# Value projection phase: weight blocks and modulation rows prefetched explicitly, stores moved to the GpSimd DMA queue, Pool added to the manual schedule

A Trainium2 kernel in Tile, reviewed for correctness before it was run.

## The reference

~~~python
import math
import jax, jax.numpy as jnp
from jax import lax
import numpy as np
D_MODEL = 2048
BATCH = 1
SEQ = 512
DEPTH = 1
CTX_LEN = 256
GRID_W = 64
HEAD_DIM = 128
DA_HEADS = 8
DA_HALF = HEAD_DIM // 2
MLA_HEADS = 8
MLA_NOPE = 128
MLA_ROPE = 64
MLA_V = 128
Q_RANK = 384
KV_RANK = 256
ROPE_DIM = 64
ROPE_BASE = 10000.0
D_FF = 5632
CONV_W = 3
N_MOD = 6
EPS = 1e-6
Q_BLOCK = 128
DA_WIDTH = DA_HEADS * HEAD_DIM
MLA_WIDTH = MLA_HEADS * MLA_V
MIX_WIDTH = DA_WIDTH + MLA_WIDTH
MLA_QK = MLA_NOPE + MLA_ROPE
IN_WIDTH = 3 * DA_WIDTH + Q_RANK + KV_RANK + MLA_ROPE
DA_SCALE = 1.0 / math.sqrt(DA_HALF)
MLA_SCALE = 1.0 / math.sqrt(MLA_QK)
kernel_name = "hybrid_diffattn_mla_convffn_dit_layer"
def _rmsnorm(x, w):
    xf = x.astype(jnp.float32)
    y = xf * lax.rsqrt(jnp.mean(xf * xf, axis=-1, keepdims=True) + EPS)
    return y.astype(x.dtype) * w
def _modulate(h, shift, scale):
    return h * (1.0 + scale) + shift
def _axial_rope_tables(n_tokens):
    rows = n_tokens // GRID_W
    row = jnp.broadcast_to(jnp.arange(rows)[:, None], (rows, GRID_W)).reshape(-1).astype(jnp.float32)
    col = jnp.broadcast_to(jnp.arange(GRID_W)[None, :], (rows, GRID_W)).reshape(-1).astype(jnp.float32)
    nf = ROPE_DIM // 4
    inv = ROPE_BASE ** (-jnp.arange(nf, dtype=jnp.float32) / nf)
    ang_r = row[:, None] * inv
    ang_c = col[:, None] * inv
    return (jnp.cos(ang_r), jnp.sin(ang_r), jnp.cos(ang_c), jnp.sin(ang_c))
def _rot(x, cos, sin):
    cos = cos.astype(x.dtype)
    sin = sin.astype(x.dtype)
    x1, x2 = jnp.split(x, 2, axis=-1)
    return jnp.concatenate([x1 * cos - x2 * sin, x2 * cos + x1 * sin], axis=-1)
def _axial_rope(x, tabs):
    cos_r, sin_r, cos_c, sin_c = tabs
    xr, xc = jnp.split(x, 2, axis=-1)
    return jnp.concatenate([_rot(xr, cos_r, sin_r), _rot(xc, cos_c, sin_c)], axis=-1)
def _mixer_inputs(h, tabs, w_in, q_norm_w, kv_norm_w, w_uq, w_ukv):
    B, T, _ = h.shape
    p = h @ w_in
    o1, o2, o3 = DA_WIDTH, 2 * DA_WIDTH, 3 * DA_WIDTH
    o4 = o3 + Q_RANK
    o5 = o4 + KV_RANK
    def heads(a, n):
        return a.reshape(B, T, n, -1).transpose(0, 2, 1, 3)
    q_da = heads(p[..., :o1], DA_HEADS)
    k_da = heads(p[..., o1:o2], DA_HEADS)
    v_da = heads(p[..., o2:o3], DA_HEADS)
    c_q = _rmsnorm(p[..., o3:o4], q_norm_w)
    c_kv = _rmsnorm(p[..., o4:o5], kv_norm_w)
    k_rope = p[..., o5:][:, None]
    q_mla = heads(c_q @ w_uq, MLA_HEADS)
    kv = heads(c_kv @ w_ukv, MLA_HEADS)
    q_nope, q_rope = q_mla[..., :MLA_NOPE], q_mla[..., MLA_NOPE:]
    k_nope, v_mla = kv[..., :MLA_NOPE], kv[..., MLA_NOPE:]
    if tabs is not None:
        q_da = jnp.concatenate([_axial_rope(q_da[..., :DA_HALF], tabs), _axial_rope(q_da[..., DA_HALF:], tabs)], -1)
        k_da = jnp.concatenate([_axial_rope(k_da[..., :DA_HALF], tabs), _axial_rope(k_da[..., DA_HALF:], tabs)], -1)
        q_rope = _axial_rope(q_rope, tabs)
        k_rope = _axial_rope(k_rope, tabs)
    q_mla = jnp.concatenate([q_nope, q_rope], axis=-1)
    k_mla = jnp.concatenate([k_nope, jnp.broadcast_to(k_rope, (B, MLA_HEADS, T, MLA_ROPE))], axis=-1)
    return q_da, k_da, v_da, q_mla, k_mla, v_mla
def _diff_attend(q, k, v, lam):
    q1, q2 = jnp.split(q, 2, axis=-1)
    k1, k2 = jnp.split(k, 2, axis=-1)
    s1 = jnp.einsum('bhqd,bhkd->bhqk', q1, k1).astype(jnp.float32) * DA_SCALE
    s2 = jnp.einsum('bhqd,bhkd->bhqk', q2, k2).astype(jnp.float32) * DA_SCALE
    w = jax.nn.softmax(s1, axis=-1) - lam * jax.nn.softmax(s2, axis=-1)
    return jnp.einsum('bhqk,bhkd->bhqd', w.astype(v.dtype), v)
def _softmax_attend(q, k, v, scale):
    s = jnp.einsum('bhqd,bhkd->bhqk', q, k).astype(jnp.float32) * scale
    p = jax.nn.softmax(s, axis=-1)
    return jnp.einsum('bhqk,bhkd->bhqd', p.astype(v.dtype), v)
def _sweep(block_fn, q):
    B, H, S, d = q.shape
    nb = S // Q_BLOCK
    qb = q.reshape(B, H, nb, Q_BLOCK, d).transpose(2, 0, 1, 3, 4)
    out = lax.map(block_fn, qb)
    return out.transpose(1, 2, 0, 3, 4).reshape(B, H, S, out.shape[-1])
def _merge_heads(o_da, o_mla, subln_w, lambda_init):
    o_da = _rmsnorm(o_da, subln_w) * (1.0 - lambda_init)
    B, _, T, _ = o_da.shape
    o_da = o_da.transpose(0, 2, 1, 3).reshape(B, T, DA_WIDTH)
    o_mla = o_mla.transpose(0, 2, 1, 3).reshape(B, T, MLA_WIDTH)
    return jnp.concatenate([o_da, o_mla], axis=-1)
def _conv_ffn(h, w_up, conv_w, conv_b, w_down):
    g, u = jnp.split(h @ w_up, 2, axis=-1)
    T = g.shape[1]
    pad = CONV_W // 2
    gp = jnp.pad(g, ((0, 0), (pad, pad), (0, 0)))
    g = sum(gp[:, j:j + T] * conv_w[j] for j in range(CONV_W)) + conv_b
    return (jax.nn.silu(g) * u) @ w_down
def setup_inputs(seed: int = 0) -> dict:
    key = jax.random.key(seed)
    ks = jax.random.split(key, 24)
    f32 = jnp.float32
    def nrm(k, shape, fan_in, gain=1.0):
        return (gain * fan_in ** -0.5) * jax.random.normal(k, shape, f32)
    def gain(k, shape):
        return 1.0 + 0.05 * jax.random.normal(k, shape, f32)
    L = DEPTH
    return {
        "x": jax.random.normal(ks[0], (BATCH, SEQ, D_MODEL), f32),
        "c": jax.random.normal(ks[1], (BATCH, D_MODEL), f32),
        "ctx": jax.random.normal(ks[2], (BATCH, CTX_LEN, D_MODEL), f32),
        "c_ctx": jax.random.normal(ks[3], (D_MODEL,), f32),
        "w_ada": nrm(ks[4], (L, D_MODEL, N_MOD * D_MODEL), D_MODEL, 0.5),
        "b_ada": 0.02 * jax.random.normal(ks[5], (L, N_MOD * D_MODEL), f32),
        "norm1_w": gain(ks[6], (L, D_MODEL)),
        "w_in": nrm(ks[7], (L, D_MODEL, IN_WIDTH), D_MODEL),
        "q_norm_w": gain(ks[8], (L, Q_RANK)),
        "kv_norm_w": gain(ks[9], (L, KV_RANK)),
        "w_uq": nrm(ks[10], (L, Q_RANK, MLA_HEADS * MLA_QK), Q_RANK),
        "w_ukv": nrm(ks[11], (L, KV_RANK, MLA_HEADS * (MLA_NOPE + MLA_V)), KV_RANK),
        "lambda_q1": 0.1 * jax.random.normal(ks[12], (L, DA_HALF), f32),
        "lambda_k1": 0.1 * jax.random.normal(ks[13], (L, DA_HALF), f32),
        "lambda_q2": 0.1 * jax.random.normal(ks[14], (L, DA_HALF), f32),
        "lambda_k2": 0.1 * jax.random.normal(ks[15], (L, DA_HALF), f32),
        "subln_w": gain(ks[16], (L, HEAD_DIM)),
        "w_o": nrm(ks[17], (L, MIX_WIDTH, D_MODEL), MIX_WIDTH),
        "norm2_w": gain(ks[18], (L, D_MODEL)),
        "w_up": nrm(ks[19], (L, D_MODEL, 2 * D_FF), D_MODEL),
        "conv_w": nrm(ks[20], (L, CONV_W, D_FF), CONV_W),
        "conv_b": 0.02 * jax.random.normal(ks[21], (L, D_FF), f32),
        "w_down": nrm(ks[22], (L, D_FF, D_MODEL), D_FF),
        "final_w": gain(ks[23], (D_MODEL,)),
    }
def reference(x, c, ctx, c_ctx, w_ada, b_ada, norm1_w, w_in, q_norm_w, kv_norm_w, w_uq, w_ukv,
              lambda_q1, lambda_k1, lambda_q2, lambda_k2, subln_w, w_o, norm2_w, w_up,
              conv_w, conv_b, w_down, final_w):
    B, S, D = x.shape
    tabs = _axial_rope_tables(S)
    xc = jnp.broadcast_to(ctx, ctx.shape)
    sc_ = jax.nn.silu(c)
    scc = jax.nn.silu(c_ctx)
    for l in range(DEPTH):
        mod_x = (sc_ @ w_ada[l] + b_ada[l])[:, None, :]
        mod_c = (scc @ w_ada[l] + b_ada[l])[None, None, :]
        sh1, s1, g1, sh2, s2, g2 = jnp.split(mod_x, N_MOD, axis=-1)
        sh1c, s1c, g1c, sh2c, s2c, g2c = jnp.split(mod_c, N_MOD, axis=-1)
        lambda_init = 0.8 - 0.6 * math.exp(-0.3 * l)
        lam = (jnp.exp(jnp.sum(lambda_q1[l].astype(jnp.float32) * lambda_k1[l].astype(jnp.float32)))
               - jnp.exp(jnp.sum(lambda_q2[l].astype(jnp.float32) * lambda_k2[l].astype(jnp.float32)))
               + lambda_init)
        proj = (w_in[l], q_norm_w[l], kv_norm_w[l], w_uq[l], w_ukv[l])
        h = _modulate(_rmsnorm(x, norm1_w[l]), sh1, s1)
        hc = _modulate(_rmsnorm(xc, norm1_w[l]), sh1c, s1c)
        q_da, k_da, v_da, q_mla, k_mla, v_mla = _mixer_inputs(h, tabs, *proj)
        qc_da, kc_da, vc_da, qc_mla, kc_mla, vc_mla = _mixer_inputs(hc, None, *proj)
        k_da_all = jnp.concatenate([kc_da, k_da], axis=2)
        v_da_all = jnp.concatenate([vc_da, v_da], axis=2)
        k_mla_all = jnp.concatenate([kc_mla, k_mla], axis=2)
        v_mla_all = jnp.concatenate([vc_mla, v_mla], axis=2)
        o_da = _sweep(lambda qb: _diff_attend(qb, k_da_all, v_da_all, lam), q_da)
        o_mla = _sweep(lambda qb: _softmax_attend(qb, k_mla_all, v_mla_all, MLA_SCALE), q_mla)
        x = x + g1 * (_merge_heads(o_da, o_mla, subln_w[l], lambda_init) @ w_o[l])
        h2 = _modulate(_rmsnorm(x, norm2_w[l]), sh2, s2)
        x = x + g2 * _conv_ffn(h2, w_up[l], conv_w[l], conv_b[l], w_down[l])
        if l < DEPTH - 1:
            oc_da = _diff_attend(qc_da, kc_da, vc_da, lam)
            oc_mla = _softmax_attend(qc_mla, kc_mla, vc_mla, MLA_SCALE)
            xc = xc + g1c * (_merge_heads(oc_da, oc_mla, subln_w[l], lambda_init) @ w_o[l])
            hc2 = _modulate(_rmsnorm(xc, norm2_w[l]), sh2c, s2c)
            xc = xc + g2c * _conv_ffn(hc2, w_up[l], conv_w[l], conv_b[l], w_down[l])
    return _rmsnorm(x, final_w)
_drawn_inputs = setup_inputs
def setup_inputs(seed=0):
    import zlib
    import numpy as np
    out = dict(_drawn_inputs(seed))
    spreads = {}
    factors = {'norm1_w': 8.0,
     'q_norm_w': 8.0,
     'kv_norm_w': 8.0,
     'w_uq': 3.329,
     'lambda_q1': 7.862,
     'lambda_k1': 3.184,
     'lambda_q2': 64.0,
     'lambda_k2': 7.039,
     'subln_w': 6.104,
     'norm2_w': 3.615,
     'conv_b': 8.0}
    for name, (base, spread) in spreads.items():
        noise = np.random.default_rng([zlib.crc32(name.encode()), seed]).standard_normal(out[name].shape)
        drawn = base * np.exp(spread * noise) if base else spread * noise
        out[name] = __import__('jax').numpy.asarray(drawn.astype(out[name].dtype))
    for name, factor in factors.items():
        out[name] = (out[name] * factor).astype(out[name].dtype)
    return out
~~~

## The kernel before

This version passed the check below.

Parts that the change does not touch are left out, as marked.

~~~python
import math
from contextlib import ExitStack
import concourse.bass as bass
import concourse.tile as tile
from concourse import mybir
from concourse.masks import make_identity
from concourse._compat import with_exitstack
F32 = mybir.dt.float32
F32R = mybir.dt.float32r
BF16 = mybir.dt.bfloat16
AF = mybir.ActivationFunctionType
ALU = mybir.AluOpType
AX = mybir.AxisListType
PSUM = bass.MemoryType.PSUM
P = 128
D = 2048
KT = D // P
T = 512
C = 256
TT = T + C
GRID_W = 64
NH = 8
QR, KVR = 384, 256
DFF = 5632
NFT = DFF // P
EPS = 1e-6
LAMBDA_INIT = 0.2
DA_SCALE = 1.0 / math.sqrt(64)
MLA_SCALE = 1.0 / math.sqrt(192)
NKEY = TT // P
NQT = T // P
FC = 4
NFC = NFT // FC
DOWN_AFTER = (7, 8, 10, 11, 13, 14, 16, 17)
XS = 2
_SMALL = [("b_ada", 96), ("n1", 16), ("n2", 16), ("fw", 16), ("qn", 3), ("kvn", 2), ("sub", 1),
          ("cw", 3 * NFT), ("cb", NFT), ("lam", 256), ("cc", 2 * KT)]
OFF = {}
# ... lines 39 to 42 left out
NSMALL = _o
# ... lines 44 to 57 left out
PLAN = {
# ... lines 59 to 77 left out
class Flow:
    LAGS = {"PE": 0.2, "ACT": 0.14, "DVE": 0.14, "POOL": 0.1, "SP": 6.0, "X": 0.0}
# ... lines 80 to 173 left out
def layer_kernel(ctx: ExitStack, tc: tile.TileContext, small, rope, c_row, cc_row, x_t, ctx_t, ada, ada_k,
# ... lines 175 to 177 left out
    cst = ctx.enter_context(tc.tile_pool(name="cst", bufs=1))
    dram = ctx.enter_context(tc.tile_pool(name="dram", bufs=1, space=bass.MemoryType.DRAM))
    ps_s = tc.alloc_tile_pool(name="ps_s", bufs=2, space=PSUM)
    ps_b = tc.alloc_tile_pool(name="ps_b", bufs=4, space=PSUM)
# ... lines 182 to 185 left out
    def s_tile():
        return ps_s.tile([P, 1024], F32, tag="s", name=nm("s"))
    nb = [4]
    def b_tile(tag="b", bufs=None):
        return ps_b.tile([P, 512], F32, tag=tag, name=nm(tag), bufs=bufs or nb[0])
    def split(dst_h, dst_l, src, scale=None):
        if scale is None:
            sc.copy(dst_h, src)
# ... lines 194 to 198 left out
    def wload(src):
        raw = wp.tile([P, 1024], F32, tag="wr", name=nm("wr"), bufs=3)
        nc.sync.dma_start(raw, src)
        return raw
    def wsplit(raw):
        hi, lo = (wp.tile([P, 1024], F32R, tag=g, name=nm(g), bufs=3) for g in ("wh", "wl"))
        split(hi, lo, raw)
        return hi, lo
    def rotary_block(src):
        raw, w = wload(src), wp.tile([P, 1024], F32R, tag="wh", name=nm("wh"), bufs=3)
# ... lines 209 to 214 left out
    def split_tiles(pool, tags, shape, bufs, src, scale=None):
        hl = [pool.tile(shape, F32R, tag=g, name=nm(g), bufs=bufs) for g in tags]
# ... lines 217 to 223 left out
    sm = ctx.enter_context(tc.tile_pool(name="sm", bufs=1))
    sm.tile([P, 56], F32, name="edge")
    rim = ctx.enter_context(tc.tile_pool(name="rim", bufs=1, side="right"))
    rim.tile([P, 120], F32, name="rim")
    rp = tc.alloc_tile_pool(name="rp", bufs=1, side="right")
    ropet = rp.tile([P, 2, T], F32, name="ropet")
    smt = cst.tile([P, NSMALL], F32, name="smt")
    nc.sync.dma_start(smt, small)
    def col(name, j=0):
        o = OFF[name] + j
        return smt[:, o:o + 1]
    ident = cst.tile([P, P], F32, name="ident")
    make_identity(nc, ident)
    onesr = cst.tile([P, P], F32R, name="ones32")
    ones32 = onesr.bitcast(F32)
    ve.memset(ones32, 1.0)
    epst = cst.tile([P, 1], F32, name="epst")
    ve.memset(epst, EPS)
    modx = cst.tile([P, 96], F32, name="modx")
    modc = cst.tile([P, 16], F32, name="modc")
    a1 = cst.tile([P, 2 * KT], F32, name="a1")
    b1 = cst.tile([P, KT], F32, name="b1")
    a2 = cst.tile([P, KT], F32, name="a2")
    neglam = cst.tile([P, 1], F32, name="neglam")
    subs = cst.tile([P, 1], F32, name="subs")
    silu_c = dram.tile([1, D], F32, name="silu_c")
    q0_d = dram.tile([2, P, T], F32, name="q0_d")
    cq_d = [dram.tile([2, P, T], F32, name=f"cq_d{i}") for i in range(3)]
    ckv_d = [dram.tile([2, P, TT], F32, name=f"ckv_d{i}") for i in range(2)]
    x1_d = [dram.tile([P, T], F32, name=f"x1_d{i}") for i in range(KT)]
    o_d = [dram.tile([P, T], F32, name=f"o_d{h}") for h in range(NH)]
    kr_d = dram.tile([2, P, TT], F32, name="kr_d")
    k_d = [dram.tile([2, P, TT], F32, name=f"k_d{h}") for h in range(NH)]
    v_d = [dram.tile([4, P, 2, NKEY, P], F32, name=f"v_d{i}") for i in range(2)]
# ... lines 258 to 263 left out
    def exp_ln_tables():
        tc.keep_in_program_order(sc.preload_act_table_set("natural_log_exp_and_others"))
    def rstd(out, ssq, dim, t1, t2):
        sc.activation(out, ssq, AF.Ln, bias=epst, scale=1.0 / dim)
        sc.activation(out, out, AF.Exp, scale=-0.5)
# ... lines 269 to 272 left out
    def gemv(pool, j, srcs, bufs=2):
        w = pool.tile([P, D], F32, tag="ada", name=nm("ada"), bufs=bufs)
        nc.sync.dma_start(w, ada[j])
        for i, (vec, dst) in enumerate(srcs):
            junk = w if i == len(srcs) - 1 else pool.tile([P, D], BF16, tag="junk", name=nm("junk"), bufs=1)
            ve.tensor_tensor_reduce(out=junk, in0=w, in1=vec, op0=ALU.mult, op1=ALU.add, scale=1.0,
                                    scalar=col("b_ada", j), accum_out=dst[:, j:j + 1])
    ap_ = tc.alloc_tile_pool(name="ap", bufs=32, side="right")
    def a2k(dt=F32):
        return ap_.tile([P, 512], dt, tag="a2k", name=nm("a2k"))
    hcp = tc.alloc_tile_pool(name="hcp", bufs=17, side="right")
    def c2k(dt=F32):
        return hcp.tile([P, 512], dt, tag="c2k", name=nm("c2k"))
    st = tc.alloc_tile_pool(name="st", bufs=1, reuse_waits="tile")
    for i in range(4):
        st.tile([P, 4, 2 * P], F32, tag="adak", name=nm("adak"), bufs=4)
    st.tile([P, 640], F32, tag="wr", name=nm("wr"), bufs=2)
    st.tile([P, D], F32, tag="ada", name=nm("ada"), bufs=3)
    cb = st.tile([P, D], F32, name="cb")
    ccb = st.tile([P, D], F32, name="ccb")
    cpad = st.tile([P, KT, 32], F32, name="cpad")
    gp.memset(cpad, 0.0)
    sel = sm.tile([P, 2], F32, name="sel")
# ... lines 296 to 299 left out
    lt = cst.tile([P, 64], F32, name="lt")
    ls = cst.tile([P, 2], F32, name="ls")
# ... lines 302 to 309 left out
    TURNED = (5, 10)
    xs, cs, hx, hc = [], [], [], []
    at_x, at_c = [], []
    def load(t, kb, fn, w, lag=2.4):
        step("SP", kb / 365.0, t, fn, w=w, lag=lag)
    flow.part = "l"
# ... lines 316 to 349 left out
    def h_tile():
        return st.tile([P, TT], F32, tag="h", name=nm("h"), bufs=h_ring)
    ssq = buf(s_tile, "s", 2)
    sqs = buf(h_tile, "h", h_ring)
    LAST = (KT - 2, KT - 1)
# ... lines 355 to 371 left out
    rinv = st.tile([P, TT], F32, name="rinv")
# ... lines 373 to 393 left out
    def modulation_loads(u):
        t = T0 + PER * 2 * u
        ws = []
        for kt in (2 * u, 2 * u + 1):
            w = buf(lambda: st.tile([P, D], F32, tag="ada", name=nm("ada"), bufs=3), "ada", 3)
# ... lines 399 to 402 left out
        for j in range(4):
            w = buf(lambda: st.tile([P, 4, 2 * P], F32, tag="adak", name=nm("adak"), bufs=4), "adak", 4)
# ... lines 405 to 407 left out
        for kt in (2 * u, 2 * u + 1):
            raw = buf(lambda: st.tile([P, 640], F32, tag="wr", name=nm("wr"), bufs=2), "wr", 2)
            flow.part = f"lw{kt}"
            load(T0 + PER * kt - 12.5 if kt else 17.4, 345, lambda kt=kt, raw=raw: nc.sync.dma_start(raw(), w_g0[kt]), [raw])
            hi, lo = (buf(lambda g=g: st.tile([P, 640], F32R, tag=g, name=nm(g), bufs=3), g, 3) for g in ("wh", "wl"))
# ... lines 413 to 418 left out
    def scales(u, ws):
        flow.part = f"a{u}"
        t = T0 + PER * 2 * u - 10
        row = buf(lambda: st.tile([P, 2 * P], F32, tag="row", name=nm("row"), bufs=1), "row", 1)
# ... lines 423 to 433 left out
        for i in range(2):
            kt = 2 * u + i
            at_a[kt] = buf(lambda: None)
            step("DVE", 0.2, t + 6, lambda i=i, kt=kt: ve.tensor_scalar(
                out=a1[:, 2 * kt:2 * kt + 2], in0=acc()[:, 2 * i:2 * i + 2], scalar1=b1[:, kt:kt + 1],
                scalar2=col("n1", kt), op0=ALU.add, op1=ALU.mult), r=[acc], w=[at_a[kt]])
    def turned_shift(kt):
        w = rows[kt]
        flow.part = f"t{kt}"
        t = T0 + PER * kt - 14
        row = buf(lambda: st.tile([P, 2 * P], F32, tag="rowt", name=nm("row"), bufs=1), "rowt", 1)
        for hf in range(2):
            wt = buf(lambda: st.tile([P, 8, P], F32, tag="wt", name=nm("wt"), bufs=1), "wt", 1)
# ... lines 447 to 465 left out
        for i in range(2):
            at_b[i][kt] = b = buf(lambda: None)
            step("DVE", 0.14, t + 8.5, lambda i=i: ve.tensor_scalar(
                out=(modx, modc)[i][:, kt:kt + 1], in0=acc()[:, i:i + 1], scalar1=col("b_ada", kt), scalar2=None,
                op0=ALU.add), r=[acc], w=[b])
    def shift(kt):
        if kt in TURNED:
            turned_shift(kt)
            return
        w = rows[kt]
        t = T0 + PER * kt - 10
        for i in range(2):
            at_b[i][kt] = b = buf(lambda: None)
            d, vec = (modx, modc)[i][:, kt:kt + 1], (cb, ccb)[i]
            def dot(d=d, vec=vec):
                junk = st.tile([P, D], BF16, tag="junk", name=nm("junk"), bufs=1)
                ve.tensor_tensor_reduce(out=junk, in0=w(), in1=vec, op0=ALU.mult, op1=ALU.add, scale=1.0,
                                        scalar=col("b_ada", kt), accum_out=d)
            flow.part = f"{'dp'[i]}{kt}"
            step("DVE", 2.31, t + 2.6 * i, dot, r=[w, *wide[i]], w=[b], lag=0.2)
    def features(kt):
# ... lines 487 to 495 left out
        for i, (src, cut, c, hl, g) in enumerate(((at_x[kt], slice(0, T), slice(0, T), xh, 1.0),
                                                  (at_c[kt // 2], o, slice(T, TT), [mine] * 2, 0.6))):
            b, th = (modx, modc)[i][:, kt:kt + 1], buf(lambda: None)
            outs = ((slice(0, T),) * 2, (slice(0, C), slice(C, 2 * C)))[i]
            step("DVE", 0.665 * g, t - 4.0 + 1.2 * i, lambda h=h, c=c, src=src, cut=cut, i=i: ve.scalar_tensor_tensor(
# ... lines 501 to 525 left out
    g0s = [buf(s_tile, "s", 2) for _ in range(2)]
    g0b = [buf(b_tile, "b", 4) for _ in range(3)]
    lat_bufs = [g0s[0], g0s[0], g0s[1], g0s[1], g0b[0]]
    ctx_bufs = g0b[1:]
# ... lines 530 to 540 left out
    flow.part = "l"
    load(T0 + 30, 200, lambda: nc.sync.dma_start(ropet, rope), [buf(lambda: None)])
    step("SP", 0.4, T0 + 20, lambda: nc.sync.dma_start(silu_c, cb[0:1]), r=wide[0])
    with tc.manual_schedule(engines={mybir.EngineType.PE, mybir.EngineType.Activation, mybir.EngineType.DVE,
                                     mybir.EngineType.SP, mybir.EngineType.Pool}):
        flow.run({"PE": 1.0, "ACT": 3.8, "DVE": 5.0, "POOL": 2.0, "SP": 1.0, "X": 0.0})
    ve.tensor_tensor(neglam, ls[:, 1:2], ls[:, 0:1], op=ALU.subtract)
    ve.tensor_scalar(out=neglam, in0=neglam, scalar1=-LAMBDA_INIT, scalar2=None, op0=ALU.add)
    lat0, ctx0 = [lat0(f) for f in range(5)], [ctx0(f) for f in range(4)]
    st.release()
    wp = ctx.enter_context(tc.tile_pool(name="wp", bufs=3, reuse_waits="tile"))
    feats = list(range(7)) + [14, 15, 16]
    wsrc = iter([(w_f[f, hf], f == 6) for f in feats for hf in range(2)] + [(w_v[half, kb], False) for half in range(2) for kb in range(8)]
                + [(w_f[7 + h, hf], False) for h in range(7) for hf in range(2)])
    wready = []
    def ahead(count):
        while len(wready) < count:
            src, rotary = next(wsrc, (None, False))
            if src is None:
                return
            wready.append(rotary_block(src) if rotary else wblock(src))
    def next_block():
        ahead(1)
        return wready.pop(0)
    first = [wload(next(wsrc)[0]) for _ in range(2)]
    kv = tc.alloc_tile_pool(name="kv", bufs=1, reuse_waits="tile")
    kvs = tc.alloc_tile_pool(name="kvs", bufs=2, reuse_waits="tile")
    cb = kv.tile([P, D], F32, name="cb1")
    nc.sync.dma_start(cb, silu_c.to_broadcast([P, D]))
    zero_d = dram.tile([64, TT], F32, name="zero_d")
    z = kv.tile([P, TT], F32, tag="lt", name=nm("z"), bufs=3)[:64]
    gp.memset(z, 0.0)
    gp.dma_start(zero_d, z)
    gv = iter([64 + i for i in range(16)] + [48 + i for i in range(16)] + [32 + i for i in range(16)])
    def next_gemv(pool, count):
        for _ in range(count):
            j = next(gv, None)
            if j is not None:
                gemv(pool, j, [(cb, modx)])
    lo, hi = slice(0, 64), slice(64, 128)
    def rtmp():
        return kv.tile([P, T], F32, tag="rt", name=nm("rt"), bufs=2)
    def halves_sum(co):
        t = kv.tile([P, C], F32, tag="ct", name=nm("ct"), bufs=2)
# ... lines 585 to 587 left out
    def keys(dst, lat, co):
        k = rtmp()
        apply_rope(k, lat, rtmp)
        kh, kl = (kvs.tile([P, TT], F32R, tag=g, name=nm(g)) for g in ("kh", "kl"))
        split(kh[:, :T], kl[:, :T], k)
        split(kh[:, T:], kl[:, T:], co)
        put(dst, (kh, kl))
    def put(dst, hl):
        for i in range(2):
            nc.sync.dma_start(dst[i], hl[i].bitcast(F32))
    def stacked_queries(pool, q, scale, bufs=2):
        qs = [pool.tile([P, T], F32R, tag=f"qs{i}", name=nm("qs"), bufs=bufs) for i in range(2)]
        for i, (r, o) in enumerate(((lo, hi), (hi, lo))):
            sc.mul(qs[i][r], q[r], scale)
            ve.scalar_tensor_tensor(out=qs[i][o], in0=q[r], scalar=scale, in1=qs[i][r].bitcast(F32),
                                    op0=ALU.mult, op1=ALU.subtract)
        return qs
    def latent_norm(tiles, squares, s, width, dim, wname, dst):
        total = squares[0][:, :width]
        root = []
        def add():
            for q in squares[1:]:
                ve.tensor_tensor(total, total, q[:, :width], op=ALU.add)
            for c0, c1 in [(0, T)] if width == T else [(0, T), (T, width)]:
                pe.matmul(s[:, c0:c1], ones32, total[:, c0:c1], start=True, stop=True)
        def roots():
            r, t1, t2 = (kv.tile([P, TT], F32, tag=g, name=nm(g), bufs=1)[:, :width] for g in ("nr", "n1", "nq"))
            rstd(r, s[:, :width], dim, t1, t2)
            root.append(r)
        def scaled(i, t):
            ve.scalar_tensor_tensor(out=t, in0=t, scalar=col(wname, i), in1=root[0], op0=ALU.mult, op1=ALU.mult)
            hl = [kvs.tile([P, TT], F32R, tag=g, name=nm(g))[:, :width] for g in ("kh", "kl")]
            split(hl[0], hl[1], t)
            put(dst[i], hl)
        return [add, roots] + [lambda i=i, t=t: scaled(i, t) for i, t in enumerate(tiles)]
    for g in ("rt", "rt", "qs0", "qs1"):
        kv.tile([P, T], F32R if g[0] == "q" else F32, tag=g, name=nm(g[:2]), bufs=2 if g == "rt" else 1)
    sq = [kv.tile([P, TT], F32, tag=g, name=nm("nq"), bufs=1) for g in ("nq", "nr")]
    ckv = [kv.tile([P, TT], F32, tag="lt", name=nm("ckv"), bufs=3) for _ in range(2)]
    with tc.manual_schedule(engines={mybir.EngineType.PE, mybir.EngineType.Activation, mybir.EngineType.DVE}):
        wready.append(wsplit(first[0]))
        for q, t, lat in zip(sq, ckv, lat0):
            sc.square(q[:, :T], lat)
            sc.copy(t[:, :T], lat)
        keys(k_d[0], lat0[2], ctx0[2])
        for q, t, co in zip(sq, ckv, ctx0):
            sc.square(q[:, T:], co)
            ve.tensor_copy(t[:, T:], co)
        wready.append(wsplit(first[1]))
        keys(k_d[1], lat0[3], ctx0[3])
        q = rtmp()
        apply_rope(q, lat0[4], rtmp)
        put(q0_d, stacked_queries(kv, q, DA_SCALE, 1))
    def feature(lat, co):
        for hf in range(2):
            wh, wl = next_block()
            ws = [(hf * 8 + j, wh[:, j * P:(j + 1) * P], wl[:, j * P:(j + 1) * P]) for j in range(8)]
            def latent():
                for kt, *w in ws:
# ... lines 647 to 650 left out
            def narrow():
                for kt, _, w in ws:
                    pe.matmul(co[:, :C], w, hc[kt][0], start=False, stop=kt == KT - 1, skip_group_check=True)
            for part in (latent, wide, narrow)[::-1 if hf else 1] if co is not None else (latent,):
                part()
        ahead(2)
    def rotary_feature(lat, co):
        for hf in range(2):
            w, _ = next_block()
            for j in range(8):
                kt = hf * 8 + j
                for out, mv in ((lat, hx[kt][0]), (lat, hx[kt][1]), (co, hcb[kt])):
                    pe.matmul(out, w[:, j * P:(j + 1) * P], mv, start=kt == 0 and mv is not hx[kt][1],
                              stop=kt == KT - 1 and mv is not hx[kt][0])
        ahead(2)
    def parts_sum(src, t):
        sc.copy(t[lo], src[hi])
# ... lines 668 to 670 left out
    for f in range(7):
        lat, co = b_tile(), s_tile()[:, :T]
        if f < 6:
            feature(lat, co)
            keys(k_d[f + 2], lat, halves_sum(co))
            if f == 0:
                for part in latent_norm(ckv, sq, s_tile(), TT, KVR, "kvn", ckv_d):
                    part()
        else:
            rotary_feature(lat, co)
            lat = parts_sum(lat, kv.tile([P, T], F32, tag="qs0", name=nm("lt"), bufs=1))
            keys(kr_d, lat, parts_sum(halves_sum(co), kv.tile([P, C], F32, tag="ct", name=nm("ct"), bufs=2)))
        next_gemv(kv, 3 if f < 6 else 2)
    cq, sq = [], []
    for i in range(3):
        lat = b_tile()
        feature(lat, None)
        sq.append(kv.tile([P, TT], F32, tag=("nq", "nr", "n1")[i], name=nm("nq"), bufs=1))
        sc.square(sq[i][:, :T], lat)
        t = kv.tile([P, TT], F32, tag="lt", name=nm("cq"), bufs=3)[:, :T]
        sc.copy(t, lat)
        cq.append(t)
        next_gemv(kv, 2)
    queries = latent_norm(cq, sq, b_tile(), T, QR, "qn", cq_d)
    def values(half, vo):
        for kb in range(8):
            wh, wl = next_block()
            ahead(2)
            for j in range(2):
                kt = kb * 2 + j
                w = (wh[:, j * 512:(j + 1) * 512], wl[:, j * 512:(j + 1) * 512])
                order = (2, 3, 4, 5, 0, 1) if half and kt == KT - 1 else range(NKEY)
                for t in order:
                    src, o = (hx[kt], t * P) if t < 4 else (hc[kt], (t - 4) * P)
                    mm3(vo[t], (src[0][:, o:o + P], src[1][:, o:o + P]), w, kt == 0, kt == KT - 1)
            if not half and kb == 0:
                queries.pop(0)()
            next_gemv(kv, ((2, 2, 2, 2, 2, 1, 1, 0), (2, 2, 2, 2, 1, 1, 0, 0))[half][kb])
            if queries and kb:
                queries.pop(0)()
        return order
    with tc.manual_schedule(engines={mybir.EngineType.PE, mybir.EngineType.Activation, mybir.EngineType.DVE,
                                     mybir.EngineType.SP}):
        for half in range(2):
            s0, s1, b0, b1_ = s_tile(), s_tile(), b_tile(), b_tile()
            vo = [s0[:, :512], s0[:, 512:], s1[:, :512], s1[:, 512:]]
            vo = [b0, b1_, *vo] if half else [*vo, b0, b1_]
            order = values(half, vo)
            if not half:
                kvs.release()
                kvs = tc.alloc_tile_pool(name="kv2", bufs=6, reuse_waits="tile")
            homes = [(kvs, "v", 6)] * 6 + [(kv, g, 1) for g in ("nq", "nr", "n1")] + [(kvs, "v", 6)] * 3
            for t in order:
                hl = []
                for _ in range(2):
                    pool, g, bufs = homes.pop(0)
                    hl.append(pool.tile([P, 4, P], F32R, tag=g, name=nm(g), bufs=bufs))
                split(*hl, vo[t].rearrange("p (h d) -> p h d", h=4))
                for i, g in enumerate(hl):
                    (nc.sync, gp)[half].dma_start(v_d[half][:, :, i, t].rearrange("h p d -> p h d"), g.bitcast(F32))
    kvs.release()
    kv.release()
    hcp.release()
    ps_b.release()
    ps_b = tc.alloc_tile_pool(name="ps_a", bufs=1, space=PSUM, reuse_waits="tile")
    flow = Flow(PLAN)
    step, buf = flow.step, flow.buf
    def fetch(t, src, cols, lag=6.0):
        raw = buf(lambda: wp.tile([P, 1024], F32, tag="wr", name=nm("wr"), bufs=3), "wr", 3)
        def load():
            o = 0
            for part in src:
                nc.sync.dma_start(raw()[:, o:o + part.shape[1]], part)
                o += part.shape[1]
        step("SP", 0.5 * len(src), t - 16, load, w=[raw], lag=lag)
        return raw
    def block(t, *src):
        cols = sum(p.shape[1] for p in src)
        raw = fetch(t, src, cols)
        hi = buf(lambda: wp.tile([P, 1024], F32R, tag="wh", name=nm("wh"), bufs=3), "wh", 3)
        lo = buf(lambda: wp.tile([P, 1024], F32R, tag="wl", name=nm("wl"), bufs=3), "wl", 3)
# ... lines 752 to 756 left out
    def ready_buf(tile_):
        b = buf(lambda: tile_)
        return b
    def parts(t, hl, src, dst, of, scale=None, w=0.48, gap=0.6):
        def first():
            if scale is None:
                sc.copy(dst(hl[0]), of())
            else:
                sc.mul(dst(hl[0]), of(), scale)
        def second():
            h_, l_ = dst(hl[0]).bitcast(F32), dst(hl[1])
            if scale is None:
                ve.tensor_tensor(l_, of(), h_, op=ALU.subtract)
            else:
                ve.scalar_tensor_tensor(out=l_, in0=of(), scalar=scale, in1=h_, op0=ALU.mult, op1=ALU.subtract)
        step("ACT", w, t, first, r=[src], w=[hl[0]])
        step("DVE", w * 1.25, t + gap, second, r=[src, hl[0]], w=[hl[1]])
    def scores(t, cost, mms, reads, p, l, lcol, extra=None):
        s = buf(s_tile, "s", 2)
        m = buf(lambda: sm.tile([P, 1], F32, tag="m", name=nm("m"), bufs=4), "m", 4)
# ... lines 777 to 782 left out
        step("DVE", 0.87, t + cost + 0.2, lambda: ve.tensor_reduce(out=m(), in_=s()[:, :TT], axis=AX.X, op=ALU.max,
                                                                   negate=True), r=[s], w=[m])
        step("ACT", 0.9, t + cost + 1.2, lambda: sc.activation(p(), s()[:, :TT], AF.Exp, bias=m(), accum_out=lcol()),
             r=[s, m], w=[p, l], lag=0.25)
        if extra:
            extra(t + cost + 0.01, s)
    def weighted_values(t, pace, ws, v, vr, dst, after=None):
        po = buf(lambda: b_tile("po", 1), "po", 1)
        for kt in range(NKEY):
            pt = buf(lambda: b_tile("pt", 2), "pt", 2)
            wt = [buf(lambda g=g: dp.tile([P, T], F32R, tag=g, name=nm(g), bufs=2), g, 2) for g in ("wth", "wtl")]
            t0 = t + pace * kt
# ... lines 795 to 799 left out
            step("PE", 0.682, t0 + 2.5, lambda wt=wt, kt=kt: mm3(po(), v(kt), [b() for b in wt], kt == 0,
                                                                 kt == NKEY - 1), r=[*wt, *vr(kt)], w=[po])
        step("ACT", 0.48, t + pace * 5 + 3.4, lambda: sc.copy(dst(), po()), r=[po], w=[dst])
        if after:
            after(t + pace * 5 + 4, dst)
    dp = tc.alloc_tile_pool(name="dp", bufs=1, reuse_waits="tile")
    da = tc.alloc_tile_pool(name="da", bufs=1, reuse_waits="tile")
# ... lines 807 to 812 left out
    def vals(g):
        return buf(lambda: dp.tile([P, TT], F32R, tag=g, name=nm(g), bufs=2), g, 2)
    def weights_tile():
        return buf(lambda: dp.tile([P, TT], F32, tag="p0", name=nm("p0"), bufs=8), "p0", 8)
    SPANS = [17, 23.2, 23.2, 23.2, 23.2, 23.2, 23.2, 19] + [21, 22.8, 21, 22.8, 21, 22.8, 21, 16]
    BASE = [sum(SPANS[:i]) for i in range(17)]
    FIRST = -60.0
    for g in ("vh", "vl"):
        dp.tile([P, TT], F32R, tag=g, name=nm(g), bufs=2)
    klz = [dp.tile([P, 2, TT], F32R, name=nm("klz")) for _ in range(2)]
    da.tile([P, T], F32, tag="rt", name=nm("rt"), bufs=2)
    for _ in range(4):
        weights_tile().make()
    b_tile("po", 1)
    b_tile("f", 1)
    b_tile("pt", 2)
    zeroed = [buf(lambda t=t: t) for t in klz]
    for n_, (t, b) in enumerate(zip(klz, zeroed)):
        for i, r in enumerate((hi, lo)):
            step("SP", 0.6, FIRST + 3 * n_, lambda t=t, i=i, r=r: nc.sync.dma_start(t[r, i].bitcast(F32), zero_d), w=[b])
    queries, keys_, wvals = {}, {}, {}
    def da_buf(shape, dt, tag, n_):
        return mine([buf(lambda: da.tile(shape, dt, tag=tag, name=nm(tag), bufs=n_), "da" + tag, n_)])[0]
    def first_queries():
        qs = [da_buf([P, T], F32R, f"qs{i}", 2) for i in range(2)]
        for i in range(2):
            step("SP", 0.4, FIRST + 1, lambda i=i: nc.sync.dma_start(qs[i]().bitcast(F32), q0_d[i]), w=[qs[i]], lag=8.0)
        queries[0] = qs
    def load_keys(t, h):
        ks, kl = da_buf([P, 2, TT], F32R, "ks", 2), zeroed[h % 2]
        def load():
            for i, r in enumerate((lo, hi)):
                nc.sync.dma_start(ks()[r].bitcast(F32), k_d[h][0].rearrange("(i p) n -> p i n", i=2))
                nc.sync.dma_start(kl()[r, i].bitcast(F32), k_d[h][1][r])
        step("SP", 2.4, t, load, w=[ks, kl], lag=6.0)
        keys_[h] = ks, kl
    def load_values(t, h):
        hl = [vals(g) for g in ("vh", "vl")]
        def load():
            for i in range(2):
                nc.sync.dma_start(hl[i]().bitcast(F32), v_d[h // 4][h % 4][:, i].rearrange("p k d -> p (k d)"))
        step("SP", 0.8, t, load, w=hl)
        wvals[h] = hl
    def turned(t, src, tmp):
# ... lines 857 to 862 left out
        return q
    def stacked(t, q, make, scale):
        qs = [make(i) for i in range(2)]
        for i, (r, o) in enumerate(((lo, hi), (hi, lo))):
            step("ACT", 0.6, t + 0.7 * i, lambda i=i, r=r: sc.mul(qs[i]()[r], q()[r], scale), r=[q], w=[qs[i]])
            step("DVE", 0.62, t + 0.7 * i + 0.8, lambda i=i, r=r, o=o: ve.scalar_tensor_tensor(
                out=qs[i]()[o], in0=q()[r], scalar=scale, in1=qs[i]()[r].bitcast(F32), op0=ALU.mult,
                op1=ALU.subtract), r=[q], w=[qs[i]], lock=True)
        return qs
    def da_feature(f0, pace, h, blocks):
        f = buf(lambda: b_tile("f", 1), "f", 1)
        for kt in range(KT):
            def mm(kt=kt):
# ... lines 876 to 879 left out
        q = turned(t, f, lambda: da_buf([P, T], F32, "rt", 2))
        queries[h] = stacked(t + 3, q, lambda i: da_buf([P, T], F32R, f"qs{i}", 2), DA_SCALE)
    def da_scores(h, qt, i, t, p, l):
        q, (ks, kl), c = queries[h][i], keys_[h], slice(qt * P, qt * P + P)
        scores(t, 0.7, lambda: [(q()[:, c], ks()[:, i]), (q()[:, c], kl()[:, i])], [q, ks, kl], p, l,
               lambda: l()[:, i:i + 1])
    def small(tag, n_):
        return buf(lambda: sm.tile([P, n_], F32, tag=tag, name=nm(tag), bufs=4), tag, 4)
    first_queries()
    load_keys(FIRST + 2, 0)
    for h in range(NH):
        b, pace = BASE[h], SPANS[h] / 8
        ws = []
        for qt in range(NQT):
# ... lines 894 to 901 left out
            second = small("sl", 1)
            step("POOL", 0.4, t + 0.1, lambda rl=rl, second=second: gp.tensor_scalar(
                out=second(), in0=rl()[:, 1:2], scalar1=neglam, scalar2=None, op0=ALU.mult), r=[rl], w=[second])
            step("ACT", 0.85, t + 0.2, lambda p=ps[0], rl=rl: sc.mul(p(), p(), rl()[:, 0:1]), r=[rl], w=[ps[0]])
# ... lines 906 to 919 left out
        o = buf(lambda: dp.tile([P, T], F32, tag="o", name=nm("o"), bufs=2), "o", 2)
# ... lines 921 to 929 left out
    def open_latents():
        ap_.release()
        mc = pools["mc"] = tc.alloc_tile_pool(name="mc", bufs=1, side="right", reuse_waits="tile")
        pools["ma"] = tc.alloc_tile_pool(name="ma", bufs=1, side="right", reuse_waits="tile")
        def latents(src, width):
            hl = [mc.tile([P, width], F32R, name=nm("cn")) for _ in range(2)]
# ... lines 936 to 942 left out
    def ma_new(shape, tag, n_=1, dt=F32R):
        return pools["ma"].tile(shape, dt, tag=tag, name=nm(tag), bufs=n_)
    def ma_buf(width, tag, n_=2, dt=F32R):
        return buf(lambda: ma_new([P, width], tag, n_, dt), "ma" + tag, n_)
    rot_open = buf(lambda: None)
# ... lines 948 to 990 left out
    def raw_tile(i):
        oraw[i] = pools["mq"].tile([P, T], F32, tag="or", name=nm("or"), bufs=16)
        return oraw[i]
    def sub_norm(t, h):
        def new(g, dt=F32):
            return buf(lambda: pools["mq"].tile([P, T], dt, tag=g, name=nm(g), bufs=1), "mq" + g, 1)
# ... lines 997 to 1021 left out
    def open_outputs():
        da.release()
        pools["mq"] = tc.alloc_tile_pool(name="mq", bufs=1, reuse_waits="tile")
# ... lines 1025 to 1087 left out
    def open_projection():
# ... lines 1089 to 1091 left out
        for g in ("apa", "apb"):
            pools[g] = tc.alloc_tile_pool(name=g, bufs=16, side="right", reuse_waits="tile")
# ... lines 1094 to 1098 left out
    def a2k(dt=F32, pool=None):
        return (pool or pools["apa"]).tile([P, 512], dt, tag="a2k", name=nm("a2k"))
# ... lines 1101 to 1135 left out
    ps_b = tc.alloc_tile_pool(name="ps_c", bufs=4, space=PSUM, reuse_waits="tile")
    bp = tc.alloc_tile_pool(name="bp", bufs=16, reuse_waits="tile")
    def b2k(dt=F32):
        return bp.tile([P, 512], dt, tag="b2k", name=nm("b2k"))
    tp = tc.alloc_tile_pool(name="tp", bufs=8, reuse_waits="tile")
    wo = tc.alloc_tile_pool(name="wo", bufs=1, reuse_waits="tile")
    cb = wo.tile([P, D], F32, name="cb2")
    nc.sync.dma_start(cb, silu_c.to_broadcast([P, D]))
    def add_square(pool, ss, x, first):
        if first:
            sc.square(ss, x)
        else:
            q = pool.tile([P, T], F32, tag="sq", name=nm("sq"), bufs=2)[:, :x.shape[1]]
# ... lines 1149 to 1153 left out
    db = sm.tile([P, 8], F32, name="db")
    ve.tensor_tensor(db, modx[:, 56:64], modx[:, 48:56], op=ALU.add)
    HT = T // 2
    h0, h1 = slice(0, HT), slice(HT, T)
    halves = (h0, h1)
    x1, ss = [], wo.tile([P, T], F32, name="ss")
    gv = iter([80 + i for i in range(16)])
    def residual(dt):
        xr = wo.tile([P, T], F32, tag="xr", name=nm("xr"), bufs=4)
# ... lines 1163 to 1187 left out
    KBS = [kb for j in range(4) for kb in (j, j + 4)]
# ... lines 1189 to 1210 left out
    class Ring:
# ... lines 1212 to 1215 left out
        def pump(self):
            while self.n < len(self.items):
# ... lines 1218 to 1220 left out
                t = self.pool.tile([P, 1024], F32, tag=self.tag, name=nm(self.tag), bufs=self.bufs)
# ... lines 1222 to 1224 left out
        def used(self, key):
            self.left[key] -= 1
            self.pump()
    def half(t):
        return t[:, h0], t[:, h1]
    hf, hx, t1, t2, t3, t4 = ([None] * KT for _ in range(6))
    spare, acts, live, sums_, ready = [], {}, {}, {}, {}
    mem = {}
    FEATURES = [kb * 2 + j for kb in KBS for j in range(2)]
    def norm_tiles(kt):
        n_ = FEATURES.index(kt)
        if n_ < 6:
            hf[kt] = mem["hp"].tile([P, T], F32, tag="h", name=nm("h"), bufs=6)
        else:
            hf[kt] = mem["ff"].tile([P, T], F32, tag="al" if n_ % 4 in (2, 3) and n_ != 6 else "ah", name=nm("h"), bufs=5)
        hx[kt] = (a2k(F32R), a2k(F32R, apb) if kt >= 8 else
                  mem["hp"].tile([P, T], F32R, tag="h12", name=nm("h12"), bufs=8))
# ... lines 1242 to 1289 left out
    def gate_in(ft, g):
        t = mem["ff"].tile([P, T], F32, tag="t", name=nm("t"), bufs=1)
# ... lines 1292 to 1302 left out
    def multiply(t, u):
        ve.tensor_tensor(t, t, u, op=ALU.mult)
        hl = [mem["ff"].tile([P, T], F32R, tag=g_, name=nm(g_), bufs=5) for g_ in ("ah", "al")]
# ... lines 1306 to 1310 left out
    def kept(src):
        t = mem["mm"].tile([P, T], F32, tag="m", name=nm("m"), bufs=2)
        sc.copy(t, src)
        return t
    def put_together(dst, a, b):
        ve.tensor_tensor(b, a, b, op=ALU.add)
        ve.tensor_tensor(dst, b[:, h0], b[:, h1], op=ALU.add)
    def weight_sum(ft, i):
# ... lines 1319 to 1322 left out
        if i in (1, 2):
            sums_[ft, i] = mem["mm"].tile([P, 1024], F32, tag="ws", name=nm("ws"), bufs=2)
# ... lines 1325 to 1350 left out
    def cast(i):
        if i < last and kept_parts(i):
            ready[i] = ready[i - 8]
        elif i < last:
# ... lines 1355 to 1357 left out
            else:
                hi, lo = ([wp.tile([P, 1024], F32R, tag=g, name=nm(g), bufs=3)] for g in ("wh", "wl"))
# ... lines 1360 to 1374 left out
    def last_projection(i):
# ... lines 1376 to 1388 left out
        def square(src, c=slice(0, T)):
            if c.start == 0:
                live["q"] = wo.tile([P, T], F32, tag="sq", name=nm("sq"), bufs=2)
            sc.square(live["q"][:, c], src[:, c])
            return live["q"]
        def put(d):
            gated(12 + d, outs[d], xr[d])
            gp.dma_start(x1_d[12 + d], x1[12 + d])
# ... lines 1397 to 1405 left out
        mem["hr"] = tc.alloc_tile_pool(name="hr", bufs=1, side="right", reuse_waits="tile")
        r = mem["r"] = mem["hr"].tile([P, T], F32, name="nr")
        n1, n2 = (tp.tile([P, T], F32, tag="tp", name=nm("n")) for _ in range(2))
# ... lines 1409 to 1446 left out
        mem["ff"] = tc.alloc_tile_pool(name="ff", bufs=1, reuse_waits="tile")
        mem["hp"] = tc.alloc_tile_pool(name="hp", bufs=1, side="right", reuse_waits="tile")
# ... lines 1449 to 1489 left out
    def third_tile(i):
# ... lines 1491 to 1496 left out
        if b == 1:
            mem["hp"].release()
            mem["hr"].release()
            mem["mm"] = tc.alloc_tile_pool(name="mm", bufs=1, side="right", reuse_waits="tile")
# ... lines 1501 to 1534 left out
    def after(job):
        if job == ("u", 3):
            live[2] = {"g": live["s"][0], "u": live["s"][1], "t": gate_in(2, live["s"][0])}
        elif job[0] == "d":
            for d, po in enumerate(live["po"]):
                dt = job[2] * 2 + d
                x = mem["mm"].tile([P, T], F32, tag="xs", name=nm("xs"), bufs=XS)
# ... lines 1542 to 1553 left out
        elif k == 3:
            if f:
                acts[ft - 1] = multiply(f["t"], f["u"])
            v["g"] = mem["mm"].tile([P, T], F32, tag="g", name=nm("g"), bufs=1)
            put_together(v["g"][:, h0], v["x"], v["m1"])
            v["m5"] = kept(v["z"])
        elif k == 4:
            if f:
                finish(f["t"], acts[ft - 1])
            v["u"] = mem["mm"].tile([P, T], F32, tag="u", name=nm("u"), bufs=1)
# ... lines 1564 to 1595 left out
    def spare_tile():
        return tp.tile([P, T], F32, tag="tp", name=nm("tp"))
    BANKS = [("b", 3), ("b", 3), ("x", 1), ("z", 2), ("b", 3), ("z", 2)]
# ... lines 1599 to 1687 left out
    with tc.manual_schedule(engines={mybir.EngineType.PE, mybir.EngineType.Activation, mybir.EngineType.DVE,
# ... lines 1689 to 1695 left out
        for i, job in enumerate(jobs):
            if job == ("n", 0):
# ... lines 1698 to 1700 left out
                ps_b = tc.alloc_tile_pool(name="ps_m", bufs=3, space=PSUM, reuse_waits="tile")
                spare += [tp.tile([P, T], F32R, tag="tp", name=nm("tp")) for _ in range(8)]
# ... lines 1703 to 1711 left out
def _rope_tables(np):
# ... lines 1713 to 1715 left out
    colp = np.tile(np.arange(GRID_W), rows).astype(np.float32)
# ... lines 1717 to 1765 left out
def kernel(**inputs):
# ... lines 1767 to 1771 left out
    args = {k: nc.dram_tensor(f"in_{k}", a.shape, mybir.dt.from_np(a.dtype), kind="ExternalInput").ap()
            for k, a in arrays.items()}
    out = nc.dram_tensor("out_t", (KT, P, T), F32, kind="ExternalOutput").ap()
# ... lines 1775 to 1780 left out
~~~

## The change

The value-projection loop should no longer stall its loads behind stores and splits. Weight blocks are now fetched one trip earlier through a `raws` list and split after the trip's matmuls. Modulation rows are fetched two ahead through `load_row` and consumed by `gate`. The stores of the query latents and of the first value half move from the sync queue to the GpSimd queue, and Pool joins the program-ordered engines, so the sync queue carries only loads in this phase.

~~~diff
--- before.py
+++ after.py
@@ -591,19 +591,19 @@
         kh, kl = (kvs.tile([P, TT], F32R, tag=g, name=nm(g)) for g in ("kh", "kl"))
         split(kh[:, :T], kl[:, :T], k)
         split(kh[:, T:], kl[:, T:], co)
         put(dst, (kh, kl))
-    def put(dst, hl):
+    def put(dst, hl, queue=nc.sync):
         for i in range(2):
-            nc.sync.dma_start(dst[i], hl[i].bitcast(F32))
+            queue.dma_start(dst[i], hl[i].bitcast(F32))
     def stacked_queries(pool, q, scale, bufs=2):
         qs = [pool.tile([P, T], F32R, tag=f"qs{i}", name=nm("qs"), bufs=bufs) for i in range(2)]
         for i, (r, o) in enumerate(((lo, hi), (hi, lo))):
             sc.mul(qs[i][r], q[r], scale)
             ve.scalar_tensor_tensor(out=qs[i][o], in0=q[r], scalar=scale, in1=qs[i][r].bitcast(F32),
                                     op0=ALU.mult, op1=ALU.subtract)
         return qs
-    def latent_norm(tiles, squares, s, width, dim, wname, dst):
+    def latent_norm(tiles, squares, s, width, dim, wname, dst, queue=nc.sync):
         total = squares[0][:, :width]
         root = []
         def add():
             for q in squares[1:]:
@@ -617,9 +617,9 @@
         def scaled(i, t):
             ve.scalar_tensor_tensor(out=t, in0=t, scalar=col(wname, i), in1=root[0], op0=ALU.mult, op1=ALU.mult)
             hl = [kvs.tile([P, TT], F32R, tag=g, name=nm(g))[:, :width] for g in ("kh", "kl")]
             split(hl[0], hl[1], t)
-            put(dst[i], hl)
+            put(dst[i], hl, queue)
         return [add, roots] + [lambda i=i, t=t: scaled(i, t) for i, t in enumerate(tiles)]
     for g in ("rt", "rt", "qs0", "qs1"):
         kv.tile([P, T], F32R if g[0] == "q" else F32, tag=g, name=nm(g[:2]), bufs=2 if g == "rt" else 1)
     sq = [kv.tile([P, TT], F32, tag=g, name=nm("nq"), bufs=1) for g in ("nq", "nr")]
@@ -690,13 +690,26 @@
         t = kv.tile([P, TT], F32, tag="lt", name=nm("cq"), bufs=3)[:, :T]
         sc.copy(t, lat)
         cq.append(t)
         next_gemv(kv, 2)
-    queries = latent_norm(cq, sq, b_tile(), T, QR, "qn", cq_d)
+    queries = latent_norm(cq, sq, b_tile(), T, QR, "qn", cq_d, gp)
+    raws, rows = [], []
+    def load_row():
+        j = next(gv, None)
+        if j is not None:
+            w = kv.tile([P, D], F32, tag="ada", name=nm("ada"), bufs=2)
+            nc.sync.dma_start(w, ada[j])
+            rows.append((j, w))
+    def gate():
+        j, w = rows.pop(0)
+        ve.tensor_tensor_reduce(out=w, in0=w, in1=cb, op0=ALU.mult, op1=ALU.add, scale=1.0,
+                                scalar=col("b_ada", j), accum_out=modx[:, j:j + 1])
+        load_row()
     def values(half, vo):
         for kb in range(8):
-            wh, wl = next_block()
-            ahead(2)
+            if half < 1 or kb < 7:
+                raws.append(wload(next(wsrc)[0]))
+            wh, wl = wready.pop(0)
             for j in range(2):
                 kt = kb * 2 + j
                 w = (wh[:, j * 512:(j + 1) * 512], wl[:, j * 512:(j + 1) * 512])
                 order = (2, 3, 4, 5, 0, 1) if half and kt == KT - 1 else range(NKEY)
@@ -704,14 +717,19 @@
                     src, o = (hx[kt], t * P) if t < 4 else (hc[kt], (t - 4) * P)
                     mm3(vo[t], (src[0][:, o:o + P], src[1][:, o:o + P]), w, kt == 0, kt == KT - 1)
             if not half and kb == 0:
                 queries.pop(0)()
-            next_gemv(kv, ((2, 2, 2, 2, 2, 1, 1, 0), (2, 2, 2, 2, 1, 1, 0, 0))[half][kb])
+            wready.append(wsplit(raws.pop(0)))
+            for _ in range(((2, 2, 2, 2, 2, 1, 1, 0), (2, 2, 2, 2, 1, 1, 0, 0))[half][kb]):
+                gate()
             if queries and kb:
                 queries.pop(0)()
         return order
     with tc.manual_schedule(engines={mybir.EngineType.PE, mybir.EngineType.Activation, mybir.EngineType.DVE,
-                                     mybir.EngineType.SP}):
+                                     mybir.EngineType.SP, mybir.EngineType.Pool}):
+        raws.append(wload(next(wsrc)[0]))
+        load_row()
+        load_row()
         for half in range(2):
             s0, s1, b0, b1_ = s_tile(), s_tile(), b_tile(), b_tile()
             vo = [s0[:, :512], s0[:, 512:], s1[:, :512], s1[:, 512:]]
             vo = [b0, b1_, *vo] if half else [*vo, b0, b1_]
@@ -726,9 +744,9 @@
                     pool, g, bufs = homes.pop(0)
                     hl.append(pool.tile([P, 4, P], F32R, tag=g, name=nm(g), bufs=bufs))
                 split(*hl, vo[t].rearrange("p (h d) -> p h d", h=4))
                 for i, g in enumerate(hl):
-                    (nc.sync, gp)[half].dma_start(v_d[half][:, :, i, t].rearrange("h p d -> p h d"), g.bitcast(F32))
+                    gp.dma_start(v_d[half][:, :, i, t].rearrange("h p d -> p h d"), g.bitcast(F32))
     kvs.release()
     kv.release()
     hcp.release()
     ps_b.release()
~~~

## The check

The check is the build for the chip, then a run in the instruction-level simulator with its race detector on. The run must end, and the outputs must be finite and agree with the reference within bounds. The ways it can end:

A. it passes
B. a data race: two accesses to the same memory (SBUF, PSUM or DRAM) that nothing orders, a PSUM bank conflict among them
C. a semaphore race: a wait that different increments can meet, or an increment or clear that is not ordered with a wait and can change what the wait sees
D. deadlock or hang: instructions wait on each other for ever, whether the build finds the cycle, the simulator stops, or the run times out
E. NaN or inf turns up in an output or on the way
F. wrong values: finite, but they differ from the reference by more than the check allows
G. a read of memory that was never written or still holds another tile's data, or an access out of bounds
H. the build refuses the kernel: no space, an operand or instruction that the hardware rules do not allow, or a check of the builder such as low-precision accumulation
I. the chip stops the program with an error

## The review, before the run

The arithmetic is unchanged. The risk lies in Python-side counts, ring reuse under program order, and the new queue for the stores.

**Weight blocks.**
- Ten features use 20 blocks. The last `ahead(2)` leaves `wready` = [v0, v1], with 22 items drawn from `wsrc`.
- The prologue loads v2. Trip n (0 to 15) loads v(n+3), pops v(n) and splits v(n+2).
- `if half < 1 or kb < 7` skips the load on trip 15 only. The last load is v17 = `w_f[7, 1]`, and trip 15 splits it.
- `raws` ends empty. `wready` ends as the two `w_f[7]` blocks, the same hand-over as before. The rotary flag is False for all of these.

**Ring `wr`, 3 slots.** v(n+3) takes the slot of v(n). That tile was split in trip n-2, or before the loop for v0 and v1. No live raw tile is displaced.

**Rings `wh`/`wl`, 3 slots.** The split of v(n+2) takes the slot of v(n-1), last read by trip n-1's matmuls. v(n) and v(n+1) stay live.

**Modulation rows.**
- `gv` holds 48 entries. The features take 6·3 + 2 + 3·2 = 26.
- The gate counts are 12 + 10 = 22, exactly the remainder, so `rows.pop(0)` never meets an empty list. The last two `load_row` calls find nothing and return.
- In `ada` (2 slots), `gate` uses row k and only then calls `load_row`, which takes row k's slot for row k+2. The DMA waits for that DVE instruction.
- `cb` is still the `kv` copy here; `cb2` is bound later.

**Name `rows`.** It rebinds the name read by `shift` and `turned_shift`. Those belong to the first flow, whose `flow.run` is already over.

**Program-order deadlock.**
- SP: a row load waits for its DVE gate, and that gate waits for a row already loaded. The next weight load comes after it. v(n+4) is first needed by trip n+2's split, while trip n+1's split uses v(n+3), already issued ahead of these rows.
- DVE: `add`, then the low split, then the gates. The low split needs ACT's copy, which needs v(n+2) loaded and trip n-1's matmuls finished.
- PE needs v(n), split two trips earlier. The ones matmul needs only `add`.
- Pool: three pairs of query stores, then the value stores. Each waits on an earlier ACT or DVE write. No edge points backwards.

**Stores and tile reuse.**
- `scaled` runs at kb 2, 3 and 4. Its `kh`/`kl` tiles are now read by GpSimd DMAs, and `kvs.release()` follows in program order. The `kv2` tiles over that space wait for those DMAs through Tile's tracking.
- In each half `homes` supplies 12 tiles for six outputs. The last three "v" tiles wait for the first three stores, which Pool issues first.
- `nq`, `nr` and `n1` are free by then, since `root` is last used at kb 4.

**DRAM order.** `cq_d` and `v_d` are Tile DRAM tiles. Later sync loads get a semaphore wait on the GpSimd DMAs. The old second half already relied on this for `v_d[1]`.

**DMA legality.** Sources are bitcast to F32 and destinations are F32, so there is no cast. A value store is 128 × 4 runs of 512 bytes, the shape the second half already sent from this queue. No PSUM operand reaches GpSimd.

**PSUM.** The `s` and `b` tiles are requested and first written in the same order as before: trip 0's matmuls, then the query sum. `start` and `stop` flags are untouched.

**Space and numerics.** No new tag or larger tile appears. `gate` issues the same instruction as `gemv` with one source. Everything read has been written.

**Least trusted place.** Adding Pool to the manual engines while the `kvs` to `kv2` change-over now depends on Pool's DMAs. The orders worked through above contain no cycle.

Chances: A 88%, B 2%, C 1%, D 4%, E 0.5%, F 1.5%, G 1%, H 1.5%, I 0.5%.

Forecast: A

## The result

The version passed the check. It also gave the right result on a Trainium2 chip.

## Which parts matter

Each of these was run through the same check:

- the change without its part at lines 713 to 730 (from `mybir.EngineType.SP}):`) of the kernel before: was refused by the build ("IndexError: pop from empty list /   line 1791, in kernel: layer_kernel(tc, out_t=out, **args) /   line 733, in layer_kernel: order = values(half, vo)")

## Why

**The prologue's row loads are necessary, and a run shows it.** The change without its part at lines 713 to 730 was refused by the build with "IndexError: pop from empty list", raised under `order = values(half, vo)`. That part holds the three prologue lines, the Pool entry and the store line at 730.

The message does not print the inner frame, but counting gives it. In trip 0 `raws.append(wload(next(wsrc)[0]))` puts v2 into `raws`, so `raws.pop(0)` succeeds, and `queries.pop(0)()` finds `add`. The first `gate()` then runs `j, w = rows.pop(0)`, and nothing has filled `rows`.

Had only the `raws` line of the prologue been missing, each trip n would load v(n+2) and split it in the same trip. Trip 15 loads nothing, so its `raws.pop(0)` would meet an empty list (not run).

**Counts.** The features spend 18 + 2 + 6 = 26 of the 48 rows in `gv`, and the loop's gate table spends 12 + 10 = 22. The two `load_row()` calls give the lead, and each `gate` but the last two loads one row, so once the prologue has run the list is empty only after the last gate. One more gate would hit the same IndexError. One fewer would leave column 47 of `modx` unwritten (neither run).

For weights, `if half < 1 or kb < 7` stops the loads at v17, trip 15 splits v17, and `raws` ends empty.

**Slots.** `wr` has three slots. The load of v(n+3) in trip n replaces v(n), which was split by trip n-2 or before the loop. In `wh`/`wl`, the split of v(n+2) replaces v(n-1), whose matmuls belong to the trip before. In `ada`, row k+2 takes the slot of row k. `gate` writes the reduce first and calls `load_row()` last, so the DMA waits for an instruction that does not depend on it.

**Engine order.** On SP, trip n's weight load comes after trip n-1's row loads, which wait for DVE gates. Those gates follow the split of v(n+1), loaded in trip n-2 or, for v2, in the prologue. So the wait is for work that stands earlier in the code.

On Pool, the query stores come first, then the value stores. In each half the last three "v" tiles wait for the stores of the first output and the first store of the second. Pool issues these before any store that depends on the waiting splits. Taking tiles from `homes` without matching that store order could have made a cycle (not run).

**Stores on another queue.** `put(dst[i], hl, queue)` now has GpSimd DMAs reading `kh`/`kl`. These may still be in flight when `kvs.release()` hands the space to `kv2`. The moved value stores write `v_d[0]`, which `load_values` reads from the sync queue.

The Trainium skill's page "DMA: Bandwidth & Descriptors" says that one queue does not order two DMAs either; the completion semaphore does. The old sync-to-sync path therefore needed the same wait. Tile derives it, and the race detector found nothing.

**Not settled.** No run shows whether Pool must be in the manual schedule, or whether moving the first half's stores is needed. The left-out run stopped at the empty list before either could matter. The readers of `cq_d` and the body of `split` are partly in lines left out.

## On a chip

A simulator pass leaves open how the GpSimd-issued stores behave in time: the Trainium skill's page "SBUF — State Buffer" says their descriptors are written through ports that VectorE's 2-port modes lock, which delays them. Here the chip run is reported to have given the right result; its timing is not shown.

## The review in hindsight

The forecast was right. The deciding steps were the counts ("The gate counts are 12 + 10 = 22, exactly the remainder") together with the slot-by-slot check of `wr`, `wh`/`wl` and `ada`, and the finding that "No edge points backwards" in the program orders.

One gap is real but small. The review concludes that `rows.pop(0)` "never meets an empty list" from the totals alone. Equal totals do not prove that. What keeps the list filled at the first gate is the pair of `load_row()` calls before the loop. The run without that part has the same 22 gates and 22 remaining rows and fails in the build. The review named the prologue only for v2; its "row k+2" takes the two-row lead for granted without saying where it comes from.

It placed least trust in the Pool change-over from `kvs` to `kv2`. Nothing there failed, and the left-out run does not test it separately.

## What to carry to other kernels

When a loop is turned into an explicit prefetch with Python lists, check the list length at every pop, not only the totals: the prologue must supply the lead and the last trips must stop loading. Count each ring's slots against that lead, and write the last use of a tile before the load that reuses its slot. When stores move to another DMA queue, look for the completion wait before each reader and before each reuse of the source; for a reader, queue order did not supply it in the first place.
